# A change to a kernel

A Trainium2 kernel in raw Bass. Each change is traced through the code before it is run; then its result is given, and at the end why.

## The inputs

From the reference program:

~~~python
D_MODEL = 1024
BATCH = 1
SEQ = 512
DEPTH = 2
DEC_BATCH = 1
DEC_SEQ = 32
PAST_LEN = 512
CHUNK = 64
EPS = 1e-6
N_AB = (DEPTH + 1) // 2
N_C = DEPTH // 2
H_A = D_MODEL // 256
DK_A = 128
DV_A = 128
CONV_W = 4
A_QK = H_A * DK_A
A_V = H_A * DV_A
CONV_DIM = 2 * A_QK + A_V
H_B = D_MODEL // 256
HD_B = 128
B_W = H_B * HD_B
FOX_QBLK = 128
HQ_C = D_MODEL // 64
HKV_C = HQ_C // 4
G_C = HQ_C // HKV_C
HD_C = 64
WINDOW = 128
NB_C = WINDOW // CHUNK
H_X = 4
HD_X = 128
MEM_LEN = 256
D_FF = 4 * D_MODEL
AB_IN = CONV_DIM + A_V + 2 * H_A + 3 * B_W + H_B
AB_MIX = A_V + B_W
C_IN = (HQ_C + 2 * HKV_C) * HD_C
C_MIX = HQ_C * HD_C
kernel_name = 'hybrid_stream_gdn_fox_swa_step'
~~~

The reference program's inputs, by name, type and shape:

~~~text
x_prompt: float32 [1, 512, 1024]
mem_prompt: float32 [1, 256, 1024]
x_sample: float32 [1, 32, 1024]
state_gdn: float32 [1, 1, 4, 128, 128]
state_gdn_conv: float32 [1, 1, 3, 1536]
cache_fox_k: float32 [1, 1, 512, 4, 128]
cache_fox_v: float32 [1, 1, 512, 4, 128]
cache_fox_logf: float32 [1, 1, 512, 4]
cache_swa_k: float32 [1, 1, 128, 4, 64]
cache_swa_v: float32 [1, 1, 128, 4, 64]
cache_mem_k: float32 [2, 1, 256, 4, 128]
cache_mem_v: float32 [2, 1, 256, 4, 128]
g_mix: float32 [2, 1024]
w_in_ab: float32 [1, 1024, 3596]
conv_w_a: float32 [1, 4, 1536]
a_log_a: float32 [1, 4]
dt_bias_a: float32 [1, 4]
onorm_g_a: float32 [1, 128]
f_bias_b: float32 [1, 4]
w_out_ab: float32 [1, 1024, 1024]
w_in_c: float32 [1, 1024, 1536]
sinks_c: float32 [1, 16]
w_out_c: float32 [1, 1024, 1024]
g_mem: float32 [2, 1024]
w_xkv: float32 [2, 1024, 1024]
g_cross: float32 [2, 1024]
w_xq: float32 [2, 1024, 512]
w_xo: float32 [2, 512, 1024]
g_mlp: float32 [2, 1024]
w_up: float32 [2, 1024, 4096]
w_down: float32 [2, 4096, 1024]
g_final: float32 [1024]
~~~

## The kernel

This version passes the check below. Parts that the changes do not touch are left out, as marked.

~~~python
import concourse.bass as bass
from concourse import mybir
from contextlib import ExitStack
def build_program(nc, t):
    f32, f32r = mybir.dt.float32, mybir.dt.float32r
    ALU, ACT, AX = mybir.AluOpType, mybir.ActivationFunctionType, mybir.AxisListType
    D = t["x_prompt"].shape[2]
    NPT = t["x_prompt"].shape[1]
    NS = t["x_sample"].shape[1]
    N = NPT + NS
    HALF = N // 2
    KT = D // 128
    H = t["state_gdn"].shape[2]
    HD = 128
    NCONV = t["state_gdn_conv"].shape[3] // 128
    CW = t["conv_w_a"].shape[1]
    PAD = CW - 1
    CH = 64
    PAST = t["cache_fox_k"].shape[2]
    WIN = t["cache_swa_k"].shape[2]
# ... lines 21 to 24 left out
    NB = DFF // D
    TT = NPT // 128
    NTOK = TT + 1
    EPS = 1e-6
    BIG = 1e30
    TOK = [(j, 128 * j, 128) for j in range(TT)] + [(TT, NPT, NS)]
    UPAD = PAD + NPT + PAD + NS
    GATES = 3 * H
    LIN = {}
# ... lines 34 to 55 left out
    with ctx:
        def sem(name):
            return ctx.enter_context(nc.semaphore(name))
        cursor = [(nc.sbuf_base + 31) // 32 * 32]
        def place(name, shape, dt=f32, at=None):
            size = 4
            for n in shape[1:]:
                size *= n
            size = (size + 31) // 32 * 32
            if at is None:
                at = cursor[0]
                cursor[0] += size
            return nc.alloc_sbuf_tensor_at(name, shape, dt, offset=at)
# ... lines 69 to 71 left out
        xl_at = cursor[0]
# ... lines 73 to 81 left out
        ident = place("ident", [128, 128])
        ones = place("ones", [128, 128])
# ... lines 84 to 90 stand in the diff
        diag_mask = place("diag_mask", [128, 128])
        dist_p = place("dist_p", [128, 256])
        dist_s = place("dist_s", [NS, WIN + NS])
        NROW = 9 * KT + CW * NCONV + 1
# ... lines 95 to 97 left out
        eps_col = place("eps_col", [128, 1])
# ... lines 99 to 106 left out
        ARENA = cursor[0]
        peak = [ARENA]
        def arena(*parts):
            out, at = [], ARENA
# ... lines 111 to 122 left out
        (ua, z, vb_f, kb_f, qb_f, vb_n, Sb0, nF, PT0) = arena(
            ("ua", [128, NCONV, UPAD]), ("z", [128, H, N]),
            ("vb_f", [128, H, N]), ("kb_f", [128, H, N]), ("qb_f", [128, H, N]),
            ("vb_n", [128, NTOK, H * HD]), ("Sb0", [128, 2, N]), ("nF", [128, H, N]),
            ("PT0", [128, 2, 5 * 128]))
# ... lines 128 to 134 left out
        at = ARENA + 4 * (NCONV * UPAD + H * N)
        at = (at + 31) // 32 * 32
# ... lines 137 to 149 left out
        Gb = more("Gb", [128, NTOK, GATES])
# ... lines 151 to 153 left out
        def gbuf(name, shape):
            b = place(name, shape, f32, at=gat[0])
            size = 4
            for n in shape[1:]:
                size *= n
# ... lines 159 to 172 stand in the diff
            ("kc_rows", [128, HKV * HDC]), ("vc_rows", [128, HKV * HDC]), ("kcT", [128, 2, WIN]),
            ("SbC", [128, 2, N]), ("PTC", [128, 2, 5 * 128]))
# ... lines 175 to 184 left out
        LP = ctx.enter_context(nc.psum_tensor("LP", [128, 4, 512], f32))
        MP = ctx.enter_context(nc.psum_tensor("MP", [128, 4, 512], f32))
# ... lines 187 to 201 left out
        sq_ready, sq_used, xh_ready, xs_ready = sem("sq_ready"), sem("sq_used"), sem("xh_ready"), sem("xs_ready")
        stat_done, rstd_ready = sem("stat_done"), sem("rstd_ready")
        act_step, dve_step, pe_step = sem("act_step"), sem("dve_step"), sem("pe_step")
        stored = sem("stored")
        relu_ready, hh_ready, hsq_ready, h_ready, down_mul = (sem("relu_ready"), sem("hh_ready"),
                                                              sem("hsq_ready"), sem("h_ready"), sem("down_mul"))
        gate_pe, gate_act, gate_dve = sem("gate_pe"), sem("gate_act"), sem("gate_dve")
        conv_act, conv_dve, conv_pe = sem("conv_act"), sem("conv_dve"), sem("conv_pe")
        turn_pe, turn_act = sem("turn_pe"), sem("turn_act")
# ... lines 211 to 217 stand in the diff
        cc_loaded, cc_pe, cc_act = sem("cc_loaded"), sem("cc_pe"), sem("cc_act")
        y_pe, y_act, y_dve = sem("y_pe"), sem("y_act"), sem("y_dve")
        arena_free = sem("arena_free")
        rows_pe, rows_act = sem("rows_pe"), sem("rows_act")
        head_sq, head_sum, head_ln, head_exp, head_mul = (sem("head_sq"), sem("head_sum"), sem("head_ln"),
                                                          sem("head_exp"), sem("head_mul"))
        head_y, head_hi = sem("head_y"), sem("head_hi")
        gate_in, vpast_in = sem("gate_in"), sem("vpast_in")
        kpast_in = [sem(f"kpast_in{s}") for s in range(2)]
        s_zero, low_done = sem("s_zero"), sem("low_done")
        UNITS, GROUP = [], {}
# ... lines 229 to 234 left out
        def fox_units(sample):
            out = []
            for h in range(H):
                hd = slice(h * HD, (h + 1) * HD)
                for j, a, P in (TOK[TT:] if sample else TOK[:TT]):
# ... lines 240 to 246 left out
                    out.append(unit(kind="fox", h=h, P=P, q=[qb_f[:, h, a:a + P]], keys=[keys], scale=HD ** -0.5,
                                    S=Sb0, PT=PT0, v=v, D=HD, hi=xh[o], lo=xl[o]))
            return out
        def cross_units():
            out = []
            for h in range(0, H, 2):
                for j, a, P in TOK:
# ... lines 254 to 258 left out
                    out.append(unit(kind="cross", h=h, P=P, q=[q_x[:, g, a:a + P] for g in (h, h + 1)],
                                    keys=[[(kT[:, g, :], MEM)] for g in (h, h + 1)], scale=HD ** -0.5,
                                    S=SbX, PT=PTX, v=vv, D=HD, hi=xh[o], lo=xl[o]))
            return out
        def swa_units():
            out = []
            for h in [4 * g + e for g in range(HQ // 4) for e in range(2)]:
# ... lines 266 to 269 left out
                for j, a, P in TOK:
# ... lines 271 to 281 left out
                    out.append(unit(kind="swa", h=h, P=P, dist=dist,
                                    q=[q_c[o:o + 64, (g // 8) * 4 + g % 4, a:a + P] for g in (h, h + 2)],
                                    keys=[keys, keys], scale=1.0, S=SbC, PT=PTC, v=vv, D=HDC, hi=xh[oo], lo=xl[oo]))
            return out
        group("fox_p", fox_units(False))
        group("fox_s", fox_units(True))
        group("cross0", cross_units())
        group("swa", swa_units())
        group("cross1", cross_units())
# ... lines 291 to 303 stand in the diff
            l = int(name[-1]) if name[-1].isdigit() else 0
            if name in ("in_a", "in_b", "in_c", "mem0", "mem1", "xq0", "xq1", "out0", "out1"):
# ... lines 306 to 314 left out
        def _(sp):
# ... lines 316 to 403 left out
            sp.wait_ge(stored, 16 * STORES_TOTAL)
        @block.gpsimd
        def _(pool):
            n = [0]
            def step(inst):
                inst.then_inc(mask_done, 1)
# ... lines 410 to 416 stand in the diff
            step(pool.memset(chunk_rows[:, :, :], 0.0))
            for c in range(2):
                step(pool.memset(chunk_rows[64 * c:64 * c + 64, c, :], 1.0))
            def select(m, pattern, base, mult, op, fill):
                step(pool.affine_select(out=m, in_=m, pattern=pattern, base=base, channel_multiplier=mult,
                                        compare_op=op, fill=fill))
# ... lines 423 to 433 stand in the diff
                step(pool.memset(part, 1.0))
            for n_, s in enumerate(LEVELS):
                part = level[:, n_, :].rearrange("p (b r c) -> p b r c", r=2, c=s)[:, :, 1, :]
                select(part, [[-2 * s, 64 // s], [0, s]], 0, 1, ALU.is_ge, 0.0)
            step(pool.iota(dist_p[:, :], [[-1, 256]], base=128, channel_multiplier=1,
                           allow_small_or_imprecise_dtypes=True))
            step(pool.iota(dist_s[:, :], [[-1, WIN + NS]], base=WIN, channel_multiplier=1,
# ... lines 441 to 453 left out
        def _(pe):
# ... lines 455 to 496 left out
            def attention(name):
                u0, count = GROUP[name]
                def scores(u):
                    U = UNITS[u]
                    if u >= 2:
                        pe.wait_ge(ex_ready, u - 1)
                    for g in range(U["G"]):
                        at = g * U["nk"]
                        for kT, n in U["keys"][g]:
                            mm = pe.matmul(LP[0:U["P"], 2 * (u % 2) + at // 512, at % 512:at % 512 + n], U["q"][g],
                                           kT, start=True, stop=True, skip_group_check=True)
                            at += n
                    mm.then_inc(sc_ready, 1)
                def turn(u):
                    U = UNITS[u]
                    P, G_ = U["P"], U["G"]
# ... lines 513 to 515 left out
                    for g in range(G_):
                        at = g * U["nk"]
# ... lines 518 to 523 left out
                def values(u):
                    U = UNITS[u]
                    P, G_, last = U["P"], U["G"], len(U["v"]) - 1
                    pe.wait_ge(pt_ready, u + 1)
                    if u >= 2:
                        pe.wait_ge(ol_ready, u - 1)
                    shared = len(U["v"][0][1]) < G_
                    for g in range(1 if shared else G_):
                        w = (G_ if shared else 1) * P
                        for c, (n, v) in enumerate(U["v"]):
                            at = (c * G_ + g) * P
                            mm = pe.matmul(MP[0:U["D"], 2 + u % 2, g * P:g * P + w], v[g],
# ... lines 536 to 546 stand in the diff
            pe.wait_ge(par_loaded, 16 * 16)
            pe.transpose(MP[:, 0, 0:NROW], par_rows[:, :], ident[0:NROW, 0:NROW])
            pe.transpose(MP[:, 1, 0:PAD * NCONV], conv_rows[:, :], ident[0:PAD * NCONV, 0:PAD * NCONV]
                         ).then_inc(param_turned, 1)
            pe.wait_ge(x_loaded, 16 * NTOK)
# ... lines 552 to 628 left out
            def head_sums(first, count):
                for f in range(first, first + count):
# ... lines 631 to 633 left out
                    for half, (a, b) in enumerate(TOKENS):
                        mm = pe.matmul(LP[:, 2 * (f % 2) + half, 0:HALF], ones[:, :], sq[:, f % 2, a:b],
# ... lines 636 to 639 left out
            pe.transpose(MP[0:2 * NCONV * PAD, 0, 0:128], conv_new[:, :, :, :].rearrange("p a i f -> p (a i f)"),
                         ident[:, :]).then_inc(conv_pe, 1)
# ... lines 642 to 739 stand in the diff
                product(f"out{l}", XS, None)
# ... lines 741 to 815 left out
        def _(act):
            n = [0]
            def step(inst):
                inst.then_inc(act_step, 1)
                n[0] += 1
            def settled():
                act.wait_ge(act_step, n[0])
            def store(dst, src):
                act.dma_start(dst, src).then_inc(stored, 16)
                STORES[0] += 1
# ... lines 826 to 855 left out
            def attention(name):
# ... lines 857 to 870 left out
                def pt(u):
                    U = UNITS[u]
# ... lines 873 to 882 left out
                def high(u):
                    U = UNITS[u]
# ... lines 885 to 969 left out
            for f in range(2 * H + 1):
                if f < 2 * H:
                    head_square(f, ua[:, f, 0:N])
# ... lines 973 to 975 left out
            act.copy(conv_newT[:, :], MP[0:2 * NCONV * PAD, 0, 0:128]).then_inc(conv_act, 1)
            act.wait_ge(conv_act, 2 + NCONV + 1)
# ... lines 978 to 1019 stand in the diff
                if 1 <= h <= H:
                    head_rstd(2 * H + h - 1, 1.0 / HD)
                if h >= 2:
                    act.wait_ge(head_y, h - 1)
                    act.copy(xh[:, h - 2, :], o_a[:, h - 2, :]).then_inc(head_hi, 1)
            def layer_end(l):
                product(f"out{l}")
                act.wait_ge(stored, 16 * STORES[0])
# ... lines 1028 to 1116 left out
        def _(dve):
            n = [0]
            def step(inst):
                inst.then_inc(dve_step, 1)
                n[0] += 1
                return n[0]
            def after(count):
                dve.wait_ge(dve_step, count)
            def settled():
                after(n[0])
# ... lines 1127 to 1155 left out
            def attention(name):
# ... lines 1157 to 1170 left out
                        dve.tensor_scalar(nm[0:P, s, :], nm[0:P, s, :], U["scale"], None, ALU.mult
                                          ).then_inc(nm_ready, 1)
# ... lines 1173 to 1200 left out
                def normed(u):
                    U = UNITS[u]
# ... lines 1203 to 1215 left out
                def low(u):
                    U = UNITS[u]
# ... lines 1218 to 1301 left out
            for f in range(NCONV):
# ... lines 1303 to 1305 left out
                for i in range(CW):
                    if i == 0:
                        dve.tensor_scalar(b, ua[:, f, 0:NPT], conv_w(0, f), None, ALU.mult)
                        inst = dve.tensor_scalar(e, ua[:, f, PAD + NPT:PAD + NPT + NS], conv_w(0, f), None, ALU.mult)
                    else:
# ... lines 1311 to 1313 left out
                        inst = dve.scalar_tensor_tensor(out=e, in0=ua[:, f, PAD + NPT + i:PAD + NPT + i + NS],
                                                        scalar=conv_w(i, f), in1=e, op0=ALU.mult, op1=ALU.add)
                    inst.then_inc(conv_dve, 1)
            for f in range(2 * H):
                dve.wait_ge(head_exp, f + 1)
                dve.scalar_tensor_tensor(out=ua[:, f, 0:N], in0=ua[:, f, 0:N], scalar=HD ** -0.5 if f < H else 1.0,
# ... lines 1320 to 1405 stand in the diff
                    dve.wait_ge(head_exp, f + 1)
                    dve.scalar_tensor_tensor(out=o_a[:, h, :], in0=o_a[:, h, :], scalar=column(ONORM),
# ... lines 1408 to 1410 left out
                    dve.tensor_tensor(o_a[:, h, :], o_a[:, h, :], z[:, h, :], ALU.mult).then_inc(head_y, 1)
# ... lines 1412 to 1415 left out
            def layer_end(l):
                residual_product(f"out{l}")
                dve.wait_ge(mem_act, (KT + 1) * l + 1)
                for c in range(MEM // 128):
                    inst = dve.tensor_scalar(m_rows[:, c, :], m_rows[:, c, :], mem_rs[:, c:c + 1], None, ALU.mult)
# ... lines 1421 to 1427 left out
                _, t0, panels, tpp = LIN[f"mem{l}"]
# ... lines 1429 to 1507 left out
    _, np_, d = s["x_prompt"]
    ns = s["x_sample"][1]
    _, _, h, dk, dv = s["state_gdn"]
    cw, cdim = s["state_gdn_conv"][2:]
    win, hkv, hdc = s["cache_swa_k"][2:]
    depth, _, mem, hx, hdx = s["cache_mem_k"]
# ... lines 1514 to 1526 left out
~~~

## The check

Each version is built for the chip and then run in the instruction-level simulator with its race detector on. The run must end, and the outputs must be finite and agree with the reference within bounds. A version can fail by a data race, a semaphore race, a deadlock, NaN or inf, wrong values, a read of memory that it has not written, or a refusal by the build. The simulator fills memory that was never written with NaN and refuses most reads of bytes that still belong to an earlier tile.

## Change 1, to the kernel above

~~~diff
--- before.py
+++ after.py
@@ -84,7 +84,7 @@
         upper = place("upper", [128, NPT])
         chunk_upper = place("chunk_upper", [128, 128])
         chunk_later = place("chunk_later", [128, 128])
-        chunk_strict = place("chunk_strict", [128, 128])
+        chunk_mask = place("chunk_mask", [128, 128])
         chunk_rows = place("chunk_rows", [128, 2, 128])
         LEVELS = [1, 2, 4, 8, 16, 32]
         level = place("level", [128, len(LEVELS), 128])
@@ -159,14 +159,16 @@
             gat[0] += (size + 31) // 32 * 32
             return b
         o_a = gbuf("o_a", [128, H, N])
-        dec, LT, AT, Tm, TmT, Xm, BT, kn, vbt, kbe, kd, um, wT, qe, vnew, S, brow = [
-            gbuf(n, [128, H, 128]) for n in
-            ("dec", "LT", "AT", "Tm", "TmT", "Xm", "BT", "kn", "vbt", "kbe", "kd", "um", "wT", "qe", "vnew", "S", "brow")]
-        gsm = gbuf("gsm", [128, 16])
-        eg = gbuf("eg", [128, 2, H])
-        conv_new = gbuf("conv_new", [128, 2, PAD, NCONV])
-        conv_newT = gbuf("conv_newT", [2 * NCONV * PAD, 128])
+        LT, Tm, TmT, Xm, BT, kn, vbt, kbe, vnew = [
+            gbuf(n, [128, H, 128]) for n in ("LT", "Tm", "TmT", "Xm", "BT", "kn", "vbt", "kbe", "vnew")]
+        dec = Xm
+        AT, um, wT, qe, kd = [gbuf(n, [128, 2, H, 128]) for n in ("AT", "um", "wT", "qe", "kd")]
+        S = gbuf("S", [128, 3, H, 128])
+        gsm = gbuf("gsm", [128, 2, 16])
+        eg = gbuf("eg", [128, 2, 2, H])
         assert gat[0] <= gates_at + 4 * 2 * 5 * 128
+        conv_new = place("conv_new", [128, 2, PAD, NCONV], at=xl_at)
+        conv_newT = place("conv_newT", [2 * NCONV * PAD, 128], at=xl_at + 1024)
         (q_c, k_c, v_c, v_cn, kc_out, kc_rows, vc_rows, kcT, SbC, PTC) = arena(
             ("q_c", [128, 8, N]), ("k_c", [128, 2, N]), ("v_c", [128, 2, N]),
             ("v_cn", [128, NTOK, HKV * HDC]), ("kc_out", [128, 2, HKV * HDC]),
@@ -211,7 +213,9 @@
         sc_ready, nm_ready, ex_ready, p_ready = sem("sc_ready"), sem("nm_ready"), sem("ex_ready"), sem("p_ready")
         tr_ready, pt_ready, o_ready, oh_ready, ol_ready = (sem("tr_ready"), sem("pt_ready"), sem("o_ready"),
                                                            sem("oh_ready"), sem("ol_ready"))
-        gd_pe, gd_act, gd_dve = sem("gd_pe"), sem("gd_act"), sem("gd_dve")
+        inv_pe, inv_act, inv_dve = [[sem(f"inv_{e}{half}") for half in range(2)] for e in ("pe", "act", "dve")]
+        rec_pe, rec_act, rec_dve = sem("rec_pe"), sem("rec_act"), sem("rec_dve")
+        row_pe, row_act, row_dve = sem("row_pe"), sem("row_act"), sem("row_dve")
         s_loaded = sem("s_loaded")
         mem_loaded, mem_act, mem_dve, mem_pe = sem("mem_loaded"), sem("mem_act"), sem("mem_dve"), sem("mem_pe")
         cx_loaded, cx_pe, cx_act = sem("cx_loaded"), sem("cx_pe"), sem("cx_act")
@@ -291,13 +295,31 @@
         def out_bank(U, u):
             bank = MP[0:U["D"], 2 + u % 2, 0:U["P"] * U["G"]]
             return bank.rearrange("p (g n) -> p g n", g=U["G"]) if U["G"] > 1 else bank
-        PE_GD = ["gram", "turns"] + [f"{w}{s}" for s in LEVELS[1:] for w in ("bx", "delta")] \
-            + ["uw", "ws0", "o0", "ws1", "o1"]
-        ACT_GD = ["exps", "dec", "kn", "t_copy"] + [f"x{s}" for s in LEVELS[1:]] + ["wT", "ov"]
-        DVE_GD = ["rows", "lt", "tt1", "mul"] + [f"{w}{s}" for s in LEVELS[1:] for w in ("b", "t")] \
-            + ["u", "vn0", "s0", "vn1", "s1"]
-        def at_step(steps, name, j):
+        SIZES = LEVELS[1:]
+        INV = {"pe": ["gram", "turns"] + [f"{w}{s}" for s in SIZES for w in ("x", "delta")] + ["uw"],
+               "act": ["gram", "turns"] + [f"x{s}" for s in SIZES] + ["uw"],
+               "dve": ["gram", "turns"] + [f"delta{s}" for s in SIZES]}
+        REC = {"pe": ["ws0", "ds0", "o0", "ws1", "ds1", "o1"], "dve": ["ws0", "ds0", "ws1", "ds1"]}
+        def count_of(steps, name, j):
             return j * len(steps) + steps.index(name) + 1
+        def delta_order(j):
+            main = []
+            if j < NTOK:
+                main = [("rows",), (0, "gram"), (1, "gram"), (0, "turns"), (1, "turns"), (0, "x2"), (0, "delta2"),
+                        (1, "x2")]
+                for s in SIZES[1:]:
+                    main += [(0, f"x{s}"), (1, f"delta{s // 2}"), (0, f"delta{s}"), (1, f"x{s}")]
+                main += [(1, f"delta{SIZES[-1]}"), (0, "uw"), (1, "uw")]
+            rec = []
+            if j:
+                nch = 2 if TOK[j - 1][2] == 128 else 1
+                rec = [("rec", f"{w}{c}") for c in range(nch) for w in ("ws", "ds", "o")]
+            out = []
+            for i in range(max(len(main), 1)):
+                out += main[i:i + 1]
+                if i >= 2 and (i - 2) % 4 == 0 or not main:
+                    out, rec = out + rec[:1], rec[1:]
+            return out + rec
         STORES = [0]
         block = ctx.enter_context(nc.Block())
         def loads_of(name):
@@ -410,7 +432,7 @@
                 n[0] += 1
                 pool.wait_ge(mask_done, n[0])
             for m, v in ((ident, 0.0), (ones, 1.0), (upper, 1.0), (chunk_upper, 1.0), (chunk_later, 1.0),
-                         (chunk_strict, 1.0), (diag_mask, 0.0), (eps_col, EPS), (dist_p, 0.0), (dist_s, 0.0)):
+                         (chunk_mask, 0.0), (diag_mask, 0.0), (eps_col, EPS), (dist_p, 0.0), (dist_s, 0.0)):
                 step(pool.memset(m[:, :], v))
             step(pool.memset(level[:, :, :], 0.0))
             step(pool.memset(G[:, :, :], 0.0))
@@ -423,11 +445,11 @@
             select(ident[:, :], [[-1, 128]], 0, 1, ALU.not_equal, 1.0)
             select(upper[:, :], [[1, NPT]], 0, -1, ALU.is_ge, 0.0)
             select(chunk_upper[:, :], [[1, 128]], 0, -1, ALU.is_ge, 0.0)
-            select(chunk_strict[:, :], [[1, 128]], -1, -1, ALU.is_ge, 0.0)
+            select(chunk_mask[:, :], [[1, 128]], 0, -1, ALU.is_ge, -BIG)
             select(chunk_later[:, :], [[-1, 128]], -1, 1, ALU.is_ge, 0.0)
             select(diag_mask[:, :], [[-1, 128]], 0, 1, ALU.is_ge, -BIG)
-            for m in (chunk_upper, chunk_strict):
-                select(m[0:64, 64:128], [[0, 64]], -1, 0, ALU.is_ge, 0.0)
+            for m, v in ((chunk_upper, 0.0), (chunk_mask, -BIG)):
+                select(m[0:64, 64:128], [[0, 64]], -1, 0, ALU.is_ge, v)
             select(chunk_later[64:128, 0:64], [[0, 64]], -1, 0, ALU.is_ge, 0.0)
             for n_, s in enumerate(LEVELS):
                 part = level[:, n_, :].rearrange("p (b r c) -> p b r c", r=2, c=s)[:, :, 1, :]
@@ -536,11 +558,11 @@
                                            U["PT"][0:n, u % 2, at:at + w], start=(c == 0), stop=(c == last),
                                            skip_group_check=True)
                     mm.then_inc(o_ready, 1)
-                for i in range(count + 3):
+                for i in range(-1, count + 3):
+                    if i + 1 < count:
+                        scores(u0 + i + 1)
                     if 2 <= i < count + 2:
                         turn(u0 + i - 2)
-                    if i < count:
-                        scores(u0 + i)
                     if i >= 3:
                         values(u0 + i - 3)
             pe.wait_ge(mask_done, MASKS)
@@ -642,98 +664,119 @@
             pe.wait_ge(head_mul, 2 * H)
             pe.wait_ge(conv_act, 2 + NCONV + 1)
             pe.wait_ge(gate_act, 7)
-            def delta(j, a, P):
+            def rows(j):
+                _, a, P = TOK[j]
                 nch = 2 if P == 128 else 1
-                def done(mm, name):
-                    mm.then_inc(gd_pe, 1)
-                def dv(name, jj=j):
-                    pe.wait_ge(gd_dve, at_step(DVE_GD, name, jj))
-                def ac(name, jj=j):
-                    pe.wait_ge(gd_act, at_step(ACT_GD, name, jj))
                 if j:
-                    dv("s1", j - 1)
-                    ac("ov", j - 1)
+                    pe.wait_ge(row_act, j)
+                if j >= 2:
+                    pe.wait_ge(rec_dve, count_of(REC["dve"], "ds1", j - 2))
+                    pe.wait_ge(rec_act, j - 1)
                 for h in range(H):
-                    g = Gb[0:P, j, H + h:H + h + 1].to_broadcast([P, 128])
-                    be = Gb[0:P, j, h:h + 1].to_broadcast([P, 128])
-                    kT, qT = ua[:, H + h, a:a + P], ua[:, h, a:a + P]
-                    pe.matmul(LP[:, 0, h * P:h * P + P], g, chunk_upper[0:P, 0:P], start=True, stop=True,
-                              skip_group_check=True)
-                    pe.matmul(LP[:, 1, h * P:h * P + P], be, ident[0:P, 0:P], start=True, stop=True,
-                              skip_group_check=True)
-                    pe.matmul(LP[0:P, 2, h * P:h * P + P], kT, kT, start=True, stop=True, skip_group_check=True)
-                    pe.matmul(LP[0:P, 3, h * P:h * P + P], kT, qT, start=True, stop=True, skip_group_check=True)
+                    pe.matmul(MP[:, 0, h * P:h * P + P], Gb[0:P, j, H + h:H + h + 1].to_broadcast([P, 128]),
+                              chunk_upper[0:P, 0:P], start=True, stop=True, skip_group_check=True)
                 g4 = Gb[0:P, j, H:2 * H]
-                pe.matmul(MP[0:P, 0, 0:4], chunk_upper[0:P, 0:P], g4, start=True, stop=True, skip_group_check=True)
-                mm = pe.matmul(MP[0:P, 0, 4:8], chunk_later[0:P, 0:P], g4, start=True, stop=True,
-                               skip_group_check=True)
-                C = P // nch
+                pe.matmul(MP[0:P, 3, 0:4], chunk_upper[0:P, 0:P], g4, start=True, stop=True, skip_group_check=True)
+                pe.matmul(MP[0:P, 3, 4:8], chunk_later[0:P, 0:P], g4, start=True, stop=True, skip_group_check=True)
                 for c in range(nch):
-                    mm = pe.matmul(MP[:, 0, 8 + 4 * c:12 + 4 * c], chunk_rows[0:P, c, :], g4,
+                    mm = pe.matmul(MP[:, 3, 8 + 4 * c:12 + 4 * c], chunk_rows[0:P, c, :], g4,
                                    start=True, stop=True, skip_group_check=True)
-                done(mm, "gram")
-                dv("tt1")
-                for h in range(H):
-                    pe.transpose(MP[0:P, 1, 128 * h:128 * h + 128], ua[:, H + h, a:a + P], ident[:, :])
-                    pe.transpose(MP[0:P, 2, 128 * h:128 * h + 128], ua[:, 2 * H + h, a:a + P], ident[:, :])
-                    mm = pe.transpose(MP[0:P, 3, P * h:P * h + P], TmT[0:P, h, 0:P], ident[0:P, 0:P])
-                done(mm, "turns")
-                for s in LEVELS[1:]:
-                    dv(f"b{s}")
+                mm.then_inc(row_pe, 1)
+            def inverse(half, name, j):
+                _, a, P = TOK[j]
+                b0, b1 = 2 * half, 2 * half + 1
+                heads = (2 * half, 2 * half + 1)
+                def dve_at(step_, jj=j):
+                    pe.wait_ge(inv_dve[half], count_of(INV["dve"], step_, jj))
+                def act_at(step_, jj=j):
+                    pe.wait_ge(inv_act[half], count_of(INV["act"], step_, jj))
+                def mm_(out, lhsT, rhs, start=True, stop=True):
+                    return pe.matmul(out, lhsT, rhs, start=start, stop=stop, skip_group_check=True)
+                if name == "gram":
+                    if j:
+                        act_at("uw", j - 1)
+                        dve_at("delta32", j - 1)
+                    for i, h in enumerate(heads):
+                        g = Gb[0:P, j, H + h:H + h + 1].to_broadcast([P, P])
+                        kT, qT = ua[:, H + h, a:a + P], ua[:, h, a:a + P]
+                        mm_(LP[0:P, b0, i * P:i * P + P], g, chunk_upper[0:P, 0:P], stop=False)
+                        mm_(LP[0:P, b0, i * P:i * P + P], ident[0:P, 0:P], chunk_mask[0:P, 0:P], start=False)
+                        mm_(LP[0:P, b0, (2 + i) * P:(3 + i) * P], Gb[0:P, j, h:h + 1].to_broadcast([P, P]),
+                            ident[0:P, 0:P])
+                        mm_(LP[0:P, b1, i * P:i * P + P], kT, kT)
+                        mm = mm_(LP[0:P, b1, (2 + i) * P:(3 + i) * P], kT, qT)
+                elif name == "turns":
+                    dve_at("gram")
+                    for i, h in enumerate(heads):
+                        pe.transpose(LP[0:P, b0, 128 * i:128 * i + 128], ua[:, H + h, a:a + P], ident[:, :])
+                        pe.transpose(LP[0:P, b0, 256 + 128 * i:384 + 128 * i], ua[:, 2 * H + h, a:a + P], ident[:, :])
+                        mm = pe.transpose(LP[0:P, b1, P * i:P * i + P], TmT[0:P, h, 0:P], ident[0:P, 0:P])
+                elif name[0] == "x":
+                    s = int(name[1:])
                     if s == 2:
-                        ac("t_copy")
+                        act_at("turns")
+                        dve_at("turns")
                     else:
-                        dv(f"t{s // 2}")
+                        dve_at(f"delta{s // 2}")
+                    for i, h in enumerate(heads):
+                        mm = mm_(LP[0:P, b0, i * P:i * P + P], BT[0:P, h, 0:P], Tm[0:P, h, 0:P])
+                elif name[:5] == "delta":
+                    act_at("x" + name[5:])
+                    for i, h in enumerate(heads):
+                        if name != "delta32":
+                            mm_(LP[0:P, b1, i * P:i * P + P], TmT[0:P, h, 0:P], Xm[0:P, h, 0:P])
+                        mm = mm_(LP[0:P, b1, (2 + i) * P:(3 + i) * P], Xm[0:P, h, 0:P], TmT[0:P, h, 0:P])
+                else:
+                    dve_at("delta32")
+                    for i, h in enumerate(heads):
+                        mm_(LP[0:P, b0, 128 * i:128 * i + 128], TmT[0:P, h, 0:P], vbt[0:P, h, :])
+                        mm = mm_(LP[:, b0, 256 + P * i:256 + P * i + P], kbe[0:P, h, :], TmT[0:P, h, 0:P])
+                mm.then_inc(inv_pe[half], 1)
+            def recurrence(name, j):
+                _, a, P = TOK[j]
+                c, par = int(name[-1]), j % 2
+                C = 64 if P == 128 else P
+                r = slice(c * C, c * C + C)
+                old = 2 if j == TT else c
+                if name[:2] == "ws":
+                    if c == 0:
+                        for half in range(2):
+                            pe.wait_ge(inv_act[half], count_of(INV["act"], "uw", j))
+                        pe.wait_ge(row_dve, j + 1)
+                        if j:
+                            pe.wait_ge(rec_dve, count_of(REC["dve"], "ds1", j - 1))
+                        else:
+                            pe.wait_ge(s_zero, 1)
+                        if j == TT:
+                            pe.wait_ge(s_loaded, 16)
+                    else:
+                        pe.wait_ge(rec_dve, count_of(REC["dve"], "ds0", j))
                     for h in range(H):
-                        mm = pe.matmul(LP[0:P, 2, h * P:h * P + P], BT[0:P, h, 0:P], Tm[0:P, h, 0:P],
+                        mm = pe.matmul(MP[0:P, 1, 128 * h:128 * h + 128], wT[:, par, h, 0:P], S[:, old, h, :],
                                        start=True, stop=True, skip_group_check=True)
-                    done(mm, f"bx{s}")
-                    ac(f"x{s}")
+                elif name[:2] == "ds":
+                    pe.wait_ge(rec_dve, count_of(REC["dve"], f"ws{c}", j))
                     for h in range(H):
-                        mm = pe.matmul(LP[0:P, 3, h * P:h * P + P], TmT[0:P, h, 0:P], Xm[0:P, h, 0:P],
+                        mm = pe.matmul(MP[:, 1, 128 * h:128 * h + 128], kd[r, par, h, :], vnew[r, h, :],
                                        start=True, stop=True, skip_group_check=True)
-                        mm = pe.matmul(LP[0:P, 1, h * P:h * P + P], Xm[0:P, h, 0:P], TmT[0:P, h, 0:P],
-                                       start=True, stop=True, skip_group_check=True)
-                    done(mm, f"delta{s}")
-                dv("t32")
-                dv("mul")
-                for h in range(H):
-                    pe.matmul(MP[0:P, 2, 128 * h:128 * h + 128], TmT[0:P, h, 0:P], vbt[0:P, h, :],
-                              start=True, stop=True, skip_group_check=True)
-                    mm = pe.matmul(MP[:, 3, P * h:P * h + P], kbe[0:P, h, :], TmT[0:P, h, 0:P],
-                                   start=True, stop=True, skip_group_check=True)
-                done(mm, "uw")
-                ac("wT")
-                dv("u")
-                for c in range(2):
-                    r = slice(c * C, c * C + C)
-                    if c < nch:
-                        if c == 1:
-                            dv("s0")
-                        elif j:
-                            dv("s1", j - 1)
-                        for h in range(H):
-                            mm = pe.matmul(LP[0:P, 0, 128 * h:128 * h + 128], wT[:, h, 0:P], S[:, h, :],
-                                           start=True, stop=True, skip_group_check=True)
-                        done(mm, f"ws{c}")
-                        dv(f"vn{c}")
-                        for h in range(H):
-                            pe.matmul(MP[:, 0, P * h + c * C:P * h + c * C + C], S[:, h, :], qe[:, h, r],
-                                      start=True, stop=False, skip_group_check=True)
-                            pe.matmul(MP[:, 0, P * h + c * C:P * h + c * C + C], vnew[r, h, :], AT[r, h, r],
-                                      start=False, stop=True, skip_group_check=True)
-                            mm = pe.matmul(MP[:, 1, 128 * h:128 * h + 128], kd[r, h, :], vnew[r, h, :],
-                                           start=True, stop=True, skip_group_check=True)
-                        done(mm, f"o{c}")
+                else:
+                    if j and c == 0:
+                        pe.wait_ge(rec_act, j)
+                    for h in range(H):
+                        o = MP[:, 2, P * h + c * C:P * h + c * C + C]
+                        pe.matmul(o, S[:, old, h, :], qe[:, par, h, r], start=True, stop=False, skip_group_check=True)
+                        mm = pe.matmul(o, vnew[r, h, :], AT[r, par, h, r], start=False, stop=True,
+                                       skip_group_check=True)
+                mm.then_inc(rec_pe, 1)
+            for j in range(NTOK + 1):
+                for what in delta_order(j):
+                    if what[0] == "rows":
+                        rows(j)
+                    elif what[0] == "rec":
+                        recurrence(what[1], j - 1)
                     else:
-                        pe.wait_ge(gd_pe, at_step(PE_GD, "o0", j))
-                        pe.nop().then_inc(gd_pe, 2)
-            for j, a, P in TOK:
-                if j == TT:
-                    pe.wait_ge(s_loaded, 16)
-                elif j == 0:
-                    pe.wait_ge(s_zero, 1)
-                delta(j, a, P)
+                        inverse(*what, j)
+            pe.wait_ge(rec_act, NTOK)
             head_sums(2 * H, H)
             pe.wait_ge(low_done, H)
             def layer_end(l):
@@ -978,42 +1021,62 @@
             R = NCONV * PAD
             for s, o in ((0, "o_p_gdn_conv"), (1, "o_s_gdn_conv")):
                 store(t[o][0, 0].rearrange("i (f p) -> (i f) p", p=128), conv_newT[R * s:R * s + R, :])
-            def delta(j, a, P):
-                nch = 2 if P == 128 else 1
-                def pw(name, jj=j):
-                    act.wait_ge(gd_pe, at_step(PE_GD, name, jj))
-                def dv(name, jj=j):
-                    act.wait_ge(gd_dve, at_step(DVE_GD, name, jj))
-                def done(inst):
-                    inst.then_inc(gd_act, 1)
-                pw("gram")
-                act.activation(qe[:, :, 0:P].rearrange("p h n -> p h n"),
-                               LP[:, 0, 0:H * P].rearrange("p (h n) -> p h n", h=H), ACT.Exp)
-                act.activation(gsm[0:P, 4:12], MP[0:P, 0, 0:8], ACT.Exp)
-                done(act.activation(eg[:, 0:nch, :].rearrange("p c h -> p (c h)"), MP[:, 0, 8:8 + 4 * nch], ACT.Exp))
-                dv("rows")
-                done(act.activation(dec[0:P, :, 0:P], dec[0:P, :, 0:P], ACT.Exp))
-                pw("turns")
-                done(act.copy(kn[0:P, :, :], MP[0:P, 1, :].rearrange("p (h n) -> p h n", h=H)))
-                done(act.copy(Tm[0:P, :, 0:P], MP[0:P, 3, 0:H * P].rearrange("p (h n) -> p h n", h=H)))
-                for s in LEVELS[1:]:
-                    pw(f"bx{s}")
-                    done(act.copy(Xm[0:P, :, 0:P], LP[0:P, 2, 0:H * P].rearrange("p (h n) -> p h n", h=H)))
-                pw("uw")
-                done(act.copy(wT[:, :, 0:P], MP[:, 3, 0:H * P].rearrange("p (h n) -> p h n", h=H)))
-                pw("o1")
-                done(act.copy(o_a[:, :, a:a + P], MP[:, 0, 0:H * P].rearrange("p (h n) -> p h n", h=H)))
-            for j, a, P in TOK:
-                delta(j, a, P)
-                if j == TT - 1:
-                    act.wait_ge(gd_dve, at_step(DVE_GD, "s1", j))
-                    act.wait_ge(gd_pe, at_step(PE_GD, "o1", j))
-                    store(t["o_p_gdn_state"][0, 0].rearrange("h k v -> k h v"), S[:, :, :])
-                    act.wait_ge(stored, 16 * STORES[0])
-                    act.dma_start(S[:, :, :], t["state_gdn"][0, 0].rearrange("h k v -> k h v")).then_inc(s_loaded, 16)
-            act.wait_ge(gd_dve, at_step(DVE_GD, "s1", TT))
-            store(t["o_s_gdn_state"][0, 0].rearrange("h k v -> k h v"), S[:, :, :])
-            act.wait_ge(gd_act, NTOK * len(ACT_GD))
+            act.wait_ge(ol_ready, sum(GROUP["fox_s"]))
+            act.dma_start(S[:, 2, :, :], t["state_gdn"][0, 0].rearrange("h k v -> k h v")).then_inc(s_loaded, 16)
+            def rows(j):
+                _, a, P = TOK[j]
+                nch, par = (2 if P == 128 else 1), j % 2
+                act.wait_ge(row_pe, j + 1)
+                act.activation(qe[:, par, :, 0:P], MP[:, 0, 0:H * P].rearrange("p (h n) -> p h n", h=H), ACT.Exp)
+                act.activation(gsm[0:P, par, 0:4], MP[0:P, 3, 0:4], ACT.Copy, scale=-1.0)
+                act.activation(gsm[0:P, par, 4:12], MP[0:P, 3, 0:8], ACT.Exp)
+                act.activation(eg[:, par, 0:nch, :].rearrange("p c h -> p (c h)"), MP[:, 3, 8:8 + 4 * nch], ACT.Exp
+                               ).then_inc(row_act, 1)
+            def inverse(half, name, j):
+                _, a, P = TOK[j]
+                b0, b1, par, h0 = 2 * half, 2 * half + 1, j % 2, 2 * half
+                hs = slice(h0, h0 + 2)
+                if name[:5] == "delta":
+                    return
+                act.wait_ge(inv_pe[half], count_of(INV["pe"], name, j))
+                def two_heads(bank, at, n_, rows_=P):
+                    return LP[0:rows_, bank, at:at + 2 * n_].rearrange("p (h n) -> p h n", h=2)
+                if name == "gram":
+                    act.wait_ge(row_act, j + 1)
+                    for i in range(2):
+                        inst = act.activation(dec[0:P, h0 + i, 0:P], LP[0:P, b0, i * P:i * P + P], ACT.Exp,
+                                              bias=gsm[0:P, par, h0 + i:h0 + i + 1])
+                elif name == "turns":
+                    act.copy(kn[0:P, hs, :], two_heads(b0, 0, 128))
+                    for i in range(2):
+                        act.activation(vbt[0:P, h0 + i, :], LP[0:P, b0, 256 + 128 * i:384 + 128 * i], ACT.Copy,
+                                       scale=Gb[0:P, j, h0 + i:h0 + i + 1])
+                    inst = act.copy(Tm[0:P, hs, 0:P], two_heads(b1, 0, P))
+                elif name[0] == "x":
+                    inst = act.copy(Xm[0:P, hs, 0:P], two_heads(b0, 0, P))
+                else:
+                    act.copy(um[0:P, par, hs, :], two_heads(b0, 0, 128))
+                    inst = act.copy(wT[:, par, hs, 0:P], two_heads(b0, 256, P, 128))
+                inst.then_inc(inv_act[half], 1)
+            def recurrence(name, j):
+                _, a, P = TOK[j]
+                if name == ("o1" if P == 128 else "o0"):
+                    act.wait_ge(rec_pe, count_of(REC["pe"], name, j))
+                    act.copy(o_a[:, :, a:a + P], MP[:, 2, 0:H * P].rearrange("p (h n) -> p h n", h=H)
+                             ).then_inc(rec_act, 1)
+            for j in range(NTOK + 1):
+                for what in delta_order(j):
+                    if what[0] == "rows":
+                        rows(j)
+                    elif what[0] == "rec":
+                        recurrence(what[1], j - 1)
+                    else:
+                        inverse(*what, j)
+            act.wait_ge(rec_dve, count_of(REC["dve"], "ds0", TT))
+            store(t["o_p_gdn_state"][0, 0].rearrange("h k v -> k h v"), S[:, 0, :, :])
+            store(t["o_s_gdn_state"][0, 0].rearrange("h k v -> k h v"), S[:, 1, :, :])
+            act.wait_ge(rec_act, NTOK)
+            act.wait_ge(stored, 16 * STORES[0])
             for h in range(H + 2):
                 if h < H:
                     head_square(2 * H + h, o_a[:, h, :])
@@ -1320,86 +1383,87 @@
                                          in1=(rstd, acc)[f % 2][:, :], op0=ALU.mult, op1=ALU.mult
                                          ).then_inc(head_mul, 1)
             dve.wait_ge(gate_act, 7)
-            dve.memset(S[:, :, :], 0.0).then_inc(s_zero, 1)
-            def delta(j, a, P):
-                nch = 2 if P == 128 else 1
-                C = P // nch
-                def pw(name, jj=j):
-                    dve.wait_ge(gd_pe, at_step(PE_GD, name, jj))
-                def aw(name, jj=j):
-                    dve.wait_ge(gd_act, at_step(ACT_GD, name, jj))
+            dve.memset(S[:, 0, :, :], 0.0).then_inc(s_zero, 1)
+            def rows(j):
+                _, a, P = TOK[j]
+                par = j % 2
+                dve.wait_ge(row_act, j + 1)
+                dve.tensor_tensor(gsm[0:P, par, 12:16], Gb[0:P, j, 0:H], gsm[0:P, par, 4:8], ALU.mult)
+                dve.tensor_tensor(qe[:, par, :, 0:P], qe[:, par, :, 0:P], ua[:, 0:H, a:a + P], ALU.mult
+                                  ).then_inc(row_dve, 1)
+            def inverse(half, name, j):
+                _, a, P = TOK[j]
+                b0, b1, par, h0 = 2 * half, 2 * half + 1, j % 2, 2 * half
+                hs = slice(h0, h0 + 2)
+                def two_heads(bank, at):
+                    return LP[0:P, bank, at:at + 2 * P].rearrange("p (h n) -> p h n", h=2)
+                def over(m):
+                    return m.rearrange("p (o n) -> p o n", o=1).to_broadcast([P, 2, P])
                 def done(inst):
-                    inst.then_inc(gd_dve, 1)
-                def own(name):
-                    dve.wait_ge(gd_dve, at_step(DVE_GD, name, j))
-                def heads(v):
-                    return v.rearrange("p (h n) -> p h n", h=H)
-                def over(m):
-                    return m.rearrange("p (o n) -> p o n", o=1).to_broadcast([P, H, P])
-                pw("gram")
-                aw("exps")
-                step(dve.tensor_copy(gsm[0:P, 0:4], MP[0:P, 0, 0:4]))
-                settled()
-                for h in range(H):
-                    inst = dve.tensor_scalar(dec[0:P, h, 0:P], LP[0:P, 0, h * P:h * P + P], gsm[0:P, h:h + 1], 0.0,
-                                             ALU.subtract, ALU.min)
-                done(inst)
-                aw("dec")
-                step(dve.tensor_tensor(LT[0:P, :, 0:P], heads(LP[0:P, 2, 0:H * P]), dec[0:P, :, 0:P], ALU.mult))
-                step(dve.tensor_tensor(AT[0:P, :, 0:P], heads(LP[0:P, 3, 0:H * P]), dec[0:P, :, 0:P], ALU.mult))
-                settled()
-                step(dve.tensor_tensor(LT[0:P, :, 0:P], LT[0:P, :, 0:P], heads(LP[0:P, 1, 0:H * P]), ALU.mult))
-                step(dve.tensor_tensor(AT[0:P, :, 0:P], AT[0:P, :, 0:P], over(chunk_upper[0:P, 0:P]), ALU.mult))
-                settled()
-                done(dve.tensor_tensor(LT[0:P, :, 0:P], LT[0:P, :, 0:P], over(chunk_strict[0:P, 0:P]), ALU.mult))
-                own("lt")
-                step(dve.tensor_tensor(BT[0:P, :, 0:P], LT[0:P, :, 0:P], over(level[0:P, 0, 0:P]), ALU.mult))
-                settled()
-                done(dve.tensor_tensor(TmT[0:P, :, 0:P], over(ident[0:P, 0:P]), BT[0:P, :, 0:P], ALU.subtract))
-                aw("kn")
-                pw("turns")
-                step(dve.tensor_tensor(gsm[0:P, 12:16], Gb[0:P, j, 0:H], gsm[0:P, 4:8], ALU.mult))
-                settled()
-                for h in range(H):
-                    dve.tensor_scalar(kbe[0:P, h, :], kn[0:P, h, :], gsm[0:P, 12 + h:13 + h], None, ALU.mult)
-                    dve.tensor_scalar(kd[0:P, h, :], kn[0:P, h, :], gsm[0:P, 8 + h:9 + h], None, ALU.mult)
-                    dve.tensor_scalar(vbt[0:P, h, :], MP[0:P, 2, 128 * h:128 * h + 128], Gb[0:P, j, h:h + 1], None,
-                                      ALU.mult)
-                done(dve.tensor_tensor(qe[:, :, 0:P], qe[:, :, 0:P], ua[:, 0:H, a:a + P], ALU.mult))
-                own("tt1")
-                for n_, s in enumerate(LEVELS):
-                    if s == 1:
-                        continue
-                    if s > 2:
-                        pw(f"bx{s // 2}")
-                    done(dve.tensor_tensor(BT[0:P, :, 0:P], LT[0:P, :, 0:P], over(level[0:P, n_, 0:P]), ALU.mult))
-                    pw(f"delta{s}")
-                    if s == 2:
-                        aw("t_copy")
-                    dve.tensor_tensor(Tm[0:P, :, 0:P], Tm[0:P, :, 0:P], heads(LP[0:P, 3, 0:H * P]), ALU.subtract)
-                    done(dve.tensor_tensor(TmT[0:P, :, 0:P], TmT[0:P, :, 0:P], heads(LP[0:P, 1, 0:H * P]),
-                                           ALU.subtract))
-                    own(f"t{s}")
-                pw("uw")
-                done(dve.tensor_copy(um[0:P, :, :], heads(MP[0:P, 2, :])))
-                own("u")
-                for c in range(2):
-                    if c >= nch:
-                        dve.nop().then_inc(gd_dve, 2)
-                        continue
-                    r = slice(c * C, c * C + C)
-                    pw(f"ws{c}")
-                    done(dve.tensor_tensor(vnew[r, :, :], um[r, :, :], heads(LP[r, 0, :]), ALU.subtract))
-                    pw(f"o{c}")
+                    inst.then_inc(inv_dve[half], 1)
+                def mask(s):
+                    return dve.tensor_tensor(BT[0:P, hs, 0:P], LT[0:P, hs, 0:P],
+                                             over(level[0:P, LEVELS.index(s), 0:P]), ALU.mult)
+                if name == "gram":
+                    dve.wait_ge(inv_act[half], count_of(INV["act"], "gram", j))
+                    c = step(dve.tensor_tensor(LT[0:P, hs, 0:P], two_heads(b1, 0), dec[0:P, hs, 0:P], ALU.mult))
+                    d_ = step(dve.tensor_tensor(AT[0:P, par, hs, 0:P], two_heads(b1, 2 * P), dec[0:P, hs, 0:P],
+                                                ALU.mult))
+                    after(c)
+                    c = step(dve.tensor_tensor(LT[0:P, hs, 0:P], LT[0:P, hs, 0:P], two_heads(b0, 2 * P), ALU.mult))
+                    after(c)
+                    c = step(mask(1))
+                    after(c)
+                    done(dve.tensor_tensor(TmT[0:P, hs, 0:P], over(ident[0:P, 0:P]), BT[0:P, hs, 0:P], ALU.subtract))
+                elif name == "turns":
+                    dve.wait_ge(inv_dve[half], count_of(INV["dve"], "gram", j))
+                    c = mask(2)
+                    dve.wait_ge(row_dve, j + 1)
+                    dve.wait_ge(inv_act[half], count_of(INV["act"], "turns", j))
+                    for i in range(2):
+                        dve.tensor_scalar(kbe[0:P, h0 + i, :], kn[0:P, h0 + i, :], gsm[0:P, par, 12 + h0 + i:13 + h0 + i],
+                                          None, ALU.mult)
+                        inst = dve.tensor_scalar(kd[0:P, par, h0 + i, :], kn[0:P, h0 + i, :],
+                                                 gsm[0:P, par, 8 + h0 + i:9 + h0 + i], None, ALU.mult)
+                    done(inst)
+                elif name[:5] == "delta":
+                    s = int(name[5:])
+                    dve.wait_ge(inv_pe[half], count_of(INV["pe"], name, j))
+                    dve.wait_ge(inv_dve[half], count_of(INV["dve"], "turns" if s == 2 else f"delta{s // 2}", j))
+                    if s < SIZES[-1]:
+                        dve.tensor_tensor(Tm[0:P, hs, 0:P], Tm[0:P, hs, 0:P], two_heads(b1, 0), ALU.subtract)
+                        mask(2 * s)
+                    done(dve.tensor_tensor(TmT[0:P, hs, 0:P], TmT[0:P, hs, 0:P], two_heads(b1, 2 * P), ALU.subtract))
+            def recurrence(name, j):
+                _, a, P = TOK[j]
+                c, par = int(name[-1]), j % 2
+                C = 64 if P == 128 else P
+                r = slice(c * C, c * C + C)
+                old, new = (2, 1) if j == TT else (c, 1 - c)
+                if name[0] == "o":
+                    return
+                dve.wait_ge(rec_pe, count_of(REC["pe"], name, j))
+                if name[:2] == "ws":
+                    inst = dve.tensor_tensor(vnew[r, :, :], um[r, par, :, :],
+                                             MP[r, 1, :].rearrange("p (h n) -> p h n", h=H), ALU.subtract)
+                else:
+                    if j or c:
+                        dve.wait_ge(rec_dve, count_of(REC["dve"], f"ws{c}", j))
                     for h in range(H):
-                        inst = dve.scalar_tensor_tensor(out=S[:, h, :], in0=S[:, h, :], scalar=eg[:, c, h:h + 1],
+                        inst = dve.scalar_tensor_tensor(out=S[:, new, h, :], in0=S[:, old, h, :],
+                                                        scalar=eg[:, par, c, h:h + 1],
                                                         in1=MP[:, 1, 128 * h:128 * h + 128], op0=ALU.mult, op1=ALU.add)
-                    done(inst)
-                    own(f"s{c}")
-            for j, a, P in TOK:
-                if j == TT:
+                inst.then_inc(rec_dve, 1)
+            for j in range(NTOK + 1):
+                if j == NTOK:
                     dve.wait_ge(s_loaded, 16)
-                delta(j, a, P)
+                for what in delta_order(j):
+                    if what[0] == "rows":
+                        rows(j)
+                    elif what[0] == "rec":
+                        recurrence(what[1], j - 1)
+                    else:
+                        inverse(*what, j)
             for h in range(H + 1):
                 if h < H:
                     f = 2 * H + h
~~~

### Trace

1. The diff by hunk.
- `chunk_strict` becomes `chunk_mask`, same shape.
- Arena: nine single [128,H,128] buffers, `dec = Xm`, five parity-doubled (`AT, um, wT, qe, kd`), `S` with three versions, `gsm` and `eg` doubled. `conv_new` and `conv_newT` move to `xl_at`.
- Semaphores: `inv_*` per half, `rec_*` and `row_*` replace `gd_*`.
- `INV`, `REC`, `delta_order` replace the step tables.
- Pool: `chunk_mask` is memset 0 with -BIG fills.
- Attention on PE: scores run one iteration earlier.
- PE, ACT and DVE delta code is split into `rows` (MP banks 0, 3), `inverse` (LP banks 2·half, 2·half+1) and `recurrence` (MP banks 1, 2).

2. Space. With N=544 and H=4, `o_a` is 8704 bytes. Nine buffers of 2048 give 18432, five of 4096 give 20480, `S` 6144, `gsm` 128, `eg` 64: 53952 in all. The old sum is 8704+34816+64+32+288+512=44416, so growth is 9536. From `vb_f` to the end of `PT0` there are 3·8704+10240+4352+8704+5120=54528 bytes. If `gat` begins at `vb_f`, it fits with 576 to spare. The lines that set `gat` and `gates_at` are left out, so the assert cannot be decided from print.

3. Do the moved conv buffers meet live `xl` data? They take bytes 0..288 and 1024..1536 of `xl`, inside head 0 (2176 bytes). `act.copy(xh[:, h - 2, :], o_a...)` puts the GDN heads first, and the DVE low part for them follows `head_hi`. PE's transpose of `conv_new` precedes the ACT copy to `conv_newT`. The DMA stores of `conv_newT` are drained by the new `act.wait_ge(stored, 16 * STORES[0])` before the head loop, hence before `head_hi`. The old place lay among fox buffers, which suggests that the writing comes after fox; the lines that write `conv_new` are left out. No conflict shows.

4. Masks. `select(chunk_mask, [[1,128]], 0, -1, is_ge, -BIG)` keeps n>=p; the [0:64, 64:128] quadrant has base -1, so it always takes -BIG. The memset and select counts do not change, so `MASKS` holds. In PSUM, `g`·`chunk_upper` with `stop=False`, then `ident`·`chunk_mask` with `start=False`, gives gcum[n]+mask. The next `start=True` in that bank clears bits after this group is finished, which the Trainium skill's PSUM page allows, since data stay. Exp with bias -gcum[p] gives a decay at most 1 or zero. Does the lost strict mask leave a diagonal in `LT`? `LT` is only used through `level`. Its printed select imposes p >= 2s·b on right-half columns; with s=2 that alone would admit p=2, column 3 even under the old strict mask, breaking the block inverse. A further upper bound must therefore be on left-out lines; a bound p < 2s·b+s excludes the diagonal too. Printed lines give no fault, but this rests on an unseen bound.

5. Attention order. `scores(u)` now precedes `turn(u-3)` and follows `turn(u-4)` and `values(u-5)`. It waits `ex_ready >= u-1`, i.e. the exp of u-2. A cycle needs ACT or DVE to demand `turn(u-3)`, `values(u-4)` or later PE work before exp u-2. Their loop bodies are left out. A schedule with `pt` two behind is served, as `turn(u-4)` is earlier. The LP slot reuse is still guarded by the same `ex_ready` wait. Range check: i=-1 issues scores(u0); i+1<count ends it; turn and values are unchanged.

6. Counts. INV pe has 2+10+1=13 entries. `delta_order` issues for half 0 gram, turns, x2, delta2, x4, delta4, …, x32, delta32, uw: 13, in the list's order. Half 1 has delta2 before x4, up to delta16 before x32, then delta32 and uw: 13. ACT has 8, and returns on delta. DVE has 7; x and uw fall through without increment. REC pe: six for P=128, three for the last tile, so o0 at TT is 24+3=27 and dve ds0 is 18; no wait goes past. Every engine walks the same order, and each wait between engines names an earlier item (rows(j) names recurrence j-2, ws0(j-1) names uw j-1) or, within one item, follows the order PE, ACT, DVE. No cycle.

7. LP banks, half 0. Gram writes banks 0 and 1; ACT reads bank 0; DVE waits `inv_act` gram before reading both, so no bank conflict. Turns wait for DVE gram. x2 waits for ACT turns and DVE turns. delta_s waits for ACT x_s and writes bank 1, last read by DVE delta_{s/2} (for s=2 by ACT turns), which x_s waited for. uw writes bank 0 after delta32, which waited for ACT x32. Next gram waits ACT uw and DVE delta32. Half 1 uses banks 2 and 3.

8. MP banks. Bank 1: ws, DVE read, ds after `rec_dve` ws, next ws after `rec_dve` ds. Bank 2: o0 of j>0 waits `rec_act >= j`; ACT reads after the last o. Banks 0 and 3 are read by ACT alone; the next rows waits `row_act`. Bank 2's o pair is start then accumulate with nothing between in that bank.

9. `S` versions. Chunk 0 takes 0 to 1, chunk 1 takes 1 to 0; TT takes 2 to 1. DVE ds1 overwrites `S[0]` only after PE ds1, which follows o0, the last reader. ds0 of j+1 overwrites `S[1]` after o1 of j. The skill says matmuls complete in program order. Final prompt state is `S[0]`, sample `S[1]`: the stores match and wait for ds0 at TT. RAW on DVE: ds waits `rec_dve` ws of the same chunk, later than the preceding ds. The exempt j=0, c=0 case has memset, `s_zero`, PE ws0 and `rec_pe` between. The early load of `S[2]` waits for `ol_ready` over all fox units; if the region is as in step 2 it lands in `PT0`, whose PE reads end before that.

10. Doubled buffers, j=2 against j=0. PE `rows(2)` waits `rec_dve` ds1 of 0 and `rec_act >= 1`. This covers `qe`, `AT`, `kd`, `wT`, `um`, `gsm`, `eg`, since each new writer follows `row_pe` or `inv_pe` gram. Single `vnew`: ws0 of j is written after PE ws0, later than o1 of j-1. `dec = Xm`: ACT dec follows PE gram, after delta32; x2's copy follows DVE gram through turns. `BT`: mask(2s) follows PE delta_s, hence x_s; TmT's own read of BT is finished by the `inv_dve` gram wait.

11. Same-engine reads. The Trainium skill's VectorE page warns that the drain does not make them safe. `LT` chain has `after(c)`; `gsm` 12:16 is behind `row_dve`; delta waits the earlier delta; ACT's bias from `gsm` waits `row_act >= j+1`. The unheld `AT` op precedes the gram increment. ACT's `scale=Gb[...]` is a [P,1] operand already read by PE under the gate waits; the ScalarE page allows pointer scales. Partition slices at 64 agree for `um`, `vnew` and MP; VectorE instructions take one PSUM tensor at most.

12. Forecast. The riskiest access is the parity reuse at j=2 and after, closed by `pe.wait_ge(rec_dve, count_of(REC["dve"], "ds1", j - 2))` with `rec_act`. Remaining doubt lies in the unseen `gat` start, the level masks and the ACT/DVE attention order. The forecast is a pass.

Verdict before the run: it passes the check (chance of passing: 82 in 100).

### Result

The version passed the check.

## Why change 1 passed

A near version failed with a semaphore race:

~~~text
SemaphoreRace: Activation (I-10383) waits for semaphore $122 stored >= 224, which can be met by Activation (I-10119) (incremented it to 208), Activation (I-10120) (incremented it to 224) and also by Activation (I-10379) (incremented it to 240), Activation (I-10380) (incremented it to 256): on hardware the wait may pass after either.
~~~

From that version to this one:

~~~diff
--- before.py
+++ after.py
@@ -1077,5 +1077,5 @@
             store(t["o_s_gdn_state"][0, 0].rearrange("h k v -> k h v"), S[:, 1, :, :])
             act.wait_ge(rec_act, NTOK)
-            act.wait_ge(stored, 16 * (STORES[0] - 2))
+            act.wait_ge(stored, 16 * STORES[0])
             for h in range(H + 2):
                 if h < H:
~~~

The tightest place is the reuse of `xl_at`. `conv_newT` now lies at `xl_at + 1024` and is read by two output DMAs. The low part of the first GDN head likely overwrites those bytes; its write is on lines not printed. The order is kept by `act.wait_ge(stored, 16 * STORES[0])`, which stands after the two state stores and before the head loop that raises `head_hi`.

The near version waited for `16 * (STORES[0] - 2)`. Its message gives that as 224, with the last two stores raising the count to 240 and 256, so `STORES[0]` is 16. All four stores named were already issued. The increments to 208 and 224 are likely from the `conv_newT` stores, and those to 240 and 256 likely from the state stores. Parts of the later pair can fill the count while an earlier store is unfinished. At 256 every issued store must have finished, so no other set of increments can meet the wait.

The rule is in the message, and the DMA page of the Trainium skill states it too: two DMAs in flight on one semaphore can pass an intermediate wait early. That the near version would corrupt `conv_newT` on a chip is not run.

The trace in hindsight. The forecast was right. Step 3 decided it by naming the full `stored` drain, though it did not ask whether a smaller count would be ambiguous. The sums 53952, 44416 and 54528, the 13, 8 and 7 entries, and the counts 27 and 18 recount correctly.

Steps 2, 3, 4 and 5 rested on left-out lines: the start of `gat`, the writers of the `conv_new` and `xl` bytes, the bound in `level`, and the ACT and DVE attention bodies. The pass settles, for the simulator, the fit, the masks' values and the absence of a deadlock.

To carry over. When a buffer that a DMA still reads is moved onto reused bytes, check that the wait before the reuse asks for the full count of all DMAs issued on that semaphore, not an earlier count with later DMAs in flight, unless those later DMAs were issued only after the counted ones had finished.
